# A change to a kernel

A Trainium2 kernel in raw Bass. Each change is traced through the code before it is run; then its result is given, and at the end why.

## The inputs

From the reference program:

~~~python
D_MODEL = 1024
BATCH = 1
SEQ = 256
DEPTH = 1
GRID_W = 64
CTX_LEN = 256
A_HEADS = 8
A_HEAD_DIM = 64
D_A = A_HEADS * A_HEAD_DIM
LORA_W = 64
LORA_A = 64
LORA_G = 128
B_HEADS = 8
B_HEAD_DIM = 64
D_B = B_HEADS * B_HEAD_DIM
WIN_H = 8
WIN_W = 16
N_EXPERTS = 16
N_GROUPS = 4
EXPERTS_PER_GROUP = N_EXPERTS // N_GROUPS
TOP_K = 2
D_EXPERT = 512
RMS_EPS = 1e-6
GN_EPS = 64e-5
IN_SPLITS = (D_A, D_A, D_A, 2 * LORA_W, 2 * LORA_A, LORA_G, D_B, D_B, D_B, D_MODEL, D_MODEL)
IN_COLS = sum(IN_SPLITS)
IN_OFFSETS = tuple(int(o) for o in np.cumsum(IN_SPLITS)[:-1])
DEPTH_2 = 2
HEAD_DIM = 64
POOL_WIDTH = D_MODEL // 4
POOL_WINDOWS = (2, 4, 8, 16)
N_POOL_GROUPS = len(POOL_WINDOWS)
POOL_GC = POOL_WIDTH // N_POOL_GROUPS
ATTN_WIDTH = D_MODEL - POOL_WIDTH
N_ATTN_HEADS = ATTN_WIDTH // HEAD_DIM
DIL_PATTERNS = ((128, 1), (512, 4), (2048, 16))
HEADS_PER_PATTERN = N_ATTN_HEADS // len(DIL_PATTERNS)
ROT_DIM = HEAD_DIM // 4
ROPE_THETA = 500000.0
BLK = 128
PLE_DIM = 256
def setup_inputs(seed=0):
    out = dict(first_inputs(seed))
    for name, value in second_inputs(seed + 1).items():
        if name != "x":
            out[name + "_2"] = value
    return out
def setup_inputs(seed=0):
    import zlib
    import numpy as np
    out = dict(_drawn_inputs(seed))
    spreads = {}
    factors = {'rw_w_lora_b': 5.422,
     'rw_k_k': 2.828,
     'rw_k_a': 3.783,
     'rw_ln_g': 3.91,
     'rw_ln_b': 7.392,
     'na_q_g': 8.0,
     'na_k_g': 8.0,
     'na_rpb': 3.584,
     'norm1_2': 5.631,
     'pool_scale_2': 5.9,
     'norm2_2': 8.029,
     'norm3_2': 200.0,
     'final_norm_2': 21.448,
     'p_2': 4.937,
     'w_gate_2': 7.021,
     'w_ple_2': 4.935}
    for name, (base, spread) in spreads.items():
        noise = np.random.default_rng([zlib.crc32(name.encode()), seed]).standard_normal(out[name].shape)
        drawn = base * np.exp(spread * noise) if base else spread * noise
        out[name] = jnp.asarray(drawn.astype(out[name].dtype))
    for name, factor in factors.items():
        out[name] = (out[name] * factor).astype(out[name].dtype)
    return out
~~~

## The kernel

This version passes the check below. Parts that the changes do not touch are left out, as marked.

~~~python
from contextlib import ExitStack
import itertools
import concourse.bass as bass
from concourse import mybir
F32 = mybir.dt.float32
F32R = mybir.dt.float32r
I32 = mybir.dt.int32
ALU = mybir.AluOpType
ACT = mybir.ActivationFunctionType
AX = mybir.AxisListType.X
P = 128
KB = 1024
def two_block_kernel(nc, a, out):
    T, D = a["x"].shape[1], a["x"].shape[2]
    KT = D // P
    NT = T // P
    DA = a["rw_w0"].shape[2]
    HD = 64
# ... lines 19 to 158 left out
        before = sum(1 for m in range(n) if raw_unit(m) == raw_unit(n))
# ... lines 160 to 178 left out
        ins = act.activation(high_of(n)[:, ps], raw_of(n)[:, ps], ACT.Copy)
# ... lines 180 to 185 left out
        ins = dve.tensor_tensor(low_of(n)[:, ps], raw_of(n)[:, ps], high_of(n)[:, ps].bitcast(F32),
                                ALU.subtract)
# ... lines 188 to 1663 left out
    slotk = rtr.take("slotk", [P, NT, E])
# ... lines 1665 to 1679 left out
    slot1 = lr.take("slot1", [P, P])
# ... lines 1681 to 1683 left out
    pickd = lr.take("pickd", [P, NT, 2 * P], F32R)
# ... lines 1685 to 1700 left out
    X = {"fdone": s_macc, "fwh": s_mps, "fwl": s_mev, "gat": s_mread, "gaA": s_mrows, "gaV": s_mcolp, "hT": s_mask,
         "acc": s_yb, "tH": s_sig, "tL": s_rz, "G": s_unit, "mask": s_x, "cnt": s_bias[0], "idx": s_modw[3],
         "slots": s_gst[0], "rows": s_gst[1], "zrow": s_rt, "coll": s_qg, "u": sem("last_product_half"),
         "zero": sem("zero_row_made")}
    XB = {"fdone": N_MOD - 4, "fwh": N_MOD - 4, "fwl": N_MOD - 4, "gat": 4, "gaA": 4, "gaV": 5, "hT": 4, "acc": NT,
          "tH": 1, "tL": 1, "G": NW, "mask": 32, "cnt": 16 * 2 * H, "idx": 16, "slots": 64, "rows": 64, "zrow": 16,
          "coll": 64, "u": 0, "zero": 0}
    x_raw, x_raw0 = s_modw[0:NSLOT], (16 * (1 + (N_MOD - 4) // 2), 16 * (1 + (N_MOD - 4) // 2), 16)
    x_out, x_out0 = (s_rtd, s_bias[1]), (16, 16 * 2 * H)
    def since(name, n):
        return XB[name] + n
# ... lines 1712 to 1724 left out
    def merge_pool(pool):
# ... lines 1726 to 1739 left out
        pool.iota(slot1[:, :], pattern=[[1, P]], base=1, channel_multiplier=0, allow_small_or_imprecise_dtypes=True)
# ... lines 1741 to 1893 left out
            dve.tensor_scalar(n2st[:, 2 + t:3 + t], n2st[:, t:t + 1], 1.0 / D, EPS, ALU.mult, ALU.add
                              ).then_inc(s_var, 1)
            dve.wait_ge(s_sqrt, 2 + t)
            dve.reciprocal(n2st[:, 6 + t:7 + t], n2st[:, 4 + t:5 + t])
            dve.drain()
            dve.scalar_tensor_tensor(out=htok[:, t, :], in0=xres[:, t, :], scalar=n2st[:, 6 + t:7 + t],
                                     in1=sc2[:, :], op0=ALU.mult, op1=ALU.mult)
            dve.drain()
        else:
            dve.tensor_tensor(htok[:, t, :], htok[:, t, :], sh2[:, :], ALU.add).then_inc(s_h, 1)
    def h2low_vector(dve, j):
        dve.wait_ge(s_hH, NU_T + j + 1)
        dve.tensor_tensor(hdst(act2L, j), bank3(j), hdst(act2H, j).bitcast(F32), ALU.subtract).then_inc(s_hL, 1)
    def route_vector(dve):
        x1_vector(dve, 1, 0)
        norm2_vector(dve, 0, 1)
        x1_vector(dve, 1, 1)
        norm2_vector(dve, 0, 2)
        norm2_vector(dve, 1, 1)
        norm2_vector(dve, 1, 2)
        for j in range(4):
            h2low_vector(dve, j)
        split_low(dve, n_w3(0))
        dve.wait_ge(M["scoT"], 1)
        dve.wait_ge(M["rank"], 1)
        dve.tensor_copy(sco[:, :, :], psum[:, 6, 0:NT * E].rearrange("p (t e) -> p t e", t=NT))
        dve.drain()
        step = lambda i: dve.drain()
        step(dve.tensor_tensor(sel[:, :, :], sco[:, :, :], rbias[:, :].unsqueeze(1).to_broadcast([P, NT, E]),
                               ALU.add))
        s4 = sel[:, :, :].rearrange("p t (g e) -> p (t g) e", e=GE)
        dve.tensor_tensor(pair[:, :, 0:3], s4[:, :, 0:3], s4[:, :, 1:4], ALU.add)
        dve.tensor_tensor(pair[:, :, 3:5], s4[:, :, 0:2], s4[:, :, 2:4], ALU.add)
        step(dve.tensor_tensor(pair[:, :, 5:6], s4[:, :, 0:1], s4[:, :, 3:4], ALU.add))
        step(dve.tensor_reduce(gs4[:, :, :].rearrange("p t g -> p (t g)"), pair[:, :, :], AX, ALU.max))
        def first_max(mask, vals, ranks, n):
            tmp = tmpr[:, :, 0:n]
            step(dve.tensor_reduce(mx1[:, :], vals, AX, ALU.max))
            step(dve.tensor_tensor(tmp, vals, bc(mx1[:, :], n), ALU.is_equal))
            step(dve.tensor_tensor(tmp, tmp, ranks, ALU.mult))
            step(dve.tensor_reduce(mx1[:, :], tmp, AX, ALU.max))
            step(dve.tensor_tensor(mask, ranks, bc(mx1[:, :], n), ALU.is_equal))
        first_max(gmask[:, :, :], gs4[:, :, :], rank4[:, :, :], NG)
        g16 = gmask[:, :, :].rearrange("p t g -> p (t g)")
        s16 = s4
        step(dve.tensor_tensor(s16, s16, bc(g16, GE), ALU.mult))
        step(dve.tensor_scalar(g16, g16, -NEG, NEG, ALU.mult, ALU.add))
        step(dve.tensor_tensor(s16, s16, bc(g16, GE), ALU.add))
        first_max(oh[:, 0, :, :], sel[:, :, :], rank16[:, :, :], E)
        step(dve.scalar_tensor_tensor(out=sel[:, :, :].rearrange("p t e -> p (t e)"),
                                      in0=oh[:, 0, :, :].rearrange("p t e -> p (t e)"), scalar=4 * NEG,
                                      in1=sel[:, :, :].rearrange("p t e -> p (t e)"),
                                      op0=ALU.mult, op1=ALU.add))
        first_max(oh[:, 1, :, :], sel[:, :, :], rank16[:, :, :], E)
        dve.tensor_tensor(picked[:, :, :], oh[:, 0, :, :], oh[:, 1, :, :], ALU.add)
        dve.drain().then_inc(X["mask"], 1)
        step(dve.tensor_tensor(gate[:, :, :], picked[:, :, :], sco[:, :, :], ALU.mult))
        step(dve.tensor_reduce(mx1[:, :], gate[:, :, :], AX, ALU.add))
        step(dve.reciprocal(mx1[:, :], mx1[:, :]))
        step(dve.tensor_tensor(gate[:, :, :], gate[:, :, :], bc(mx1[:, :], E), ALU.mult))
        order_vector(dve)
    def by_place(x):
        return x.unsqueeze(1).to_broadcast([P, E, E])
    def order_vector(dve):
        def step(ins):
            dve.drain()
        dve.wait_ge(X["cnt"], since("cnt", 1))
        step(dve.scalar_tensor_tensor(out=keys[:, :], in0=psum[:, 5, 0:E], scalar=float(E), in1=rev[:, :],
                                      op0=ALU.mult, op1=ALU.add))
        step(dve.tensor_tensor(perm[:, :, :], by_place(keys[:, :]), bc(keys[:, :], E), ALU.is_gt))
        step(dve.tensor_reduce(rank[:, :], perm[:, :, :], AX, ALU.add))
        step(dve.tensor_tensor(perm[:, :, :], by_place(rank[:, :]), bc(eid[:, :], E), ALU.is_equal))
        step(dve.tensor_tensor(tmpe[:, :, :], perm[:, :, :], by_place(eid[:, :]), ALU.mult))
        step(dve.tensor_reduce(keys[:, :], tmpe[:, :, :], AX, ALU.add))
        dve.tensor_copy(idxi[:, :], keys[:, :])
        dve.drain().then_inc(X["idx"], 1)
        step(dve.tensor_copy(posn[:, :, :], psum[:, 5, E:3 * E].rearrange("p (t e) -> p t e", t=NT)))
        step(dve.scalar_tensor_tensor(out=posv[:, :, :], in0=posn[:, :, :], scalar=1.0, in1=picked[:, :, :],
                                      op0=ALU.add, op1=ALU.mult))
        for t in range(NT):
# ... lines 1974 to 1979 stand in the diff
        for t in range(NT):
# ... lines 1981 to 1986 stand in the diff
        step(dve.tensor_tensor(perm[:, :, :], perm[:, :, :], bc(startp[:, :], E), ALU.mult))
        step(dve.tensor_reduce(base_r[:, :], perm[:, :, :].rearrange("p r e -> p e r"), AX, ALU.add))
        over_t = lambda x: x.unsqueeze(1).to_broadcast([P, NT, E])
        step(dve.tensor_tensor(posn[:, :, :], posn[:, :, :], over_t(base_r[:, :]), ALU.add))
        step(dve.tensor_tensor(posn[:, :, :], posn[:, :, :], over_t(keys[:, :]), ALU.mult))
        for c in range(2):
            step(dve.tensor_tensor(posv[:, :, :], oh[:, c, :, :], posn[:, :, :], ALU.mult))
            step(dve.tensor_reduce(rowf[:, NT * c:NT * c + NT], posv[:, :, :], AX, ALU.add))
            step(dve.tensor_tensor(posv[:, :, :], oh[:, c, :, :], gate[:, :, :], ALU.mult))
            step(dve.tensor_reduce(gsel[:, NT * c:NT * c + NT], posv[:, :, :], AX, ALU.add))
        step(dve.tensor_scalar(rowf[:, :], rowf[:, :], none, None, ALU.add))
        dve.tensor_copy(rowi[:, :], rowf[:, :])
        dve.drain().then_inc(X["rows"], 1)
    def route_tensor(pe):
        for j in range(4):
            t, half = j // 2, j % 2
            pe.wait_ge(s_h, NU_T // 2 + t + 1)
            for c in range(4):
                i = pe.transpose(psum[:, j, P * c:P * (c + 1)],
                                 htok[:, t, P * (4 * half + c):P * (4 * half + c + 1)], ident[:, :])
            i.then_inc(s_hT, 1)
        n = L2 * 3 * KT
        pe.wait_ge(B["g_in"], 16 * 3 * L2)
        pe.transpose(psum[:, 5, 0:n], grow[:, :], ident[0:n, 0:n]).then_inc(B["gT"], 1)
        pe.wait_ge(s_hL, NU_T + 4)
        pe.wait_ge(M["rL"], 1)
        for k in range(KT):
            i = three_pass(pe, psum[0:E, 4, 0:T], rwH[:, k, :], rwL[:, k, :], act2H[:, k, :], act2L[:, k, :],
                           k == 0, k == KT - 1)
        i.then_inc(M["logit"], 1)
    PLW = 256
    WINS = (2, 4, 8, 16)
    AW = D - PLW
    H2 = AW // HD
    DIL = (1, 4, 16)
    STEPS_BACK = 128
    ZW = PLW + 3 * AW
    RH = HD // 4 // 2
    c2 = Region(free_off + 51 * KB + 512, FREE - 51 * KB - 512)
    band = c2.take("band", [P, 4, NT, T])
    cmask = c2.take("cmask", [P, 3, 3 * P])
    cs_t = c2.take("cs_t", [P, 2, NT, RH])
    invf = c2.take("invf", [P, RH])
    posi = c2.take("posi", [P, NT], I32)
    posf = c2.take("posf", [P, NT])
    ang = c2.take("ang", [P, NT, RH])
    kint = c2.take("kint", [P, NT, RH], I32)
    kflt = c2.take("kflt", [P, NT, RH])
    g2r = Region(gap2, 8 * KB)
    cnt = g2r.take("cnt", [P, 4, T])
    mskr = Region(free_off + 16 * KB, 4 * KB)
    dint = mskr.take("dint", [P, 3 * P], I32)
    dand = mskr.take("dand", [P, 3 * P], I32)
    C = {name: sem("c2_" + name) for name in ("vec", "done", "sin", "pos_in", "ang", "iota", "cnt")}
    def steps_pool(pool):
        pool.wait_ge(X["gat"], since("gat", 4 * len(GROUPS)))
        pool.iota(dint[:, 0:P], pattern=[[-1, P]], base=2 * T, channel_multiplier=1)
        pool.iota(dint[:, P:3 * P], pattern=[[-1, 2 * P]], base=2 * T + P, channel_multiplier=1)
        for i in range(RH):
            pool.memset(invf[:, i:i + 1], float(500000.0 ** (-2.0 * i / (2 * RH))))
        pool.drain().then_inc(C["iota"], 1)
        for t in range(NT):
            pool.dma_start(posi[:, t:t + 1], a["positions_2"][0, P * t:P * (t + 1)].unsqueeze(1)
                           ).then_inc(C["pos_in"], 16)
    def counts_pool(pool):
        pool.wait_ge(s_wdone, n_w3(max(i for i in LISTED if not small(i))) + 1)
        pool.iota(cnt[:, :, :], pattern=[[0, 4], [1, T]], base=1, channel_multiplier=0,
                  allow_small_or_imprecise_dtypes=True)
        pool.drain().then_inc(C["iota"], 1)
    def masks_pool(pool):
        pool.wait_ge(C["vec"], 1)
        for g in range(3):
            for t, k in ((0, slice(0, P)), (1, slice(P, 3 * P))):
                m = cmask[:, g, k]
                n = P * (t + 1)
                pool.affine_select(out=m, in_=m, compare_op=ALU.is_ge, fill=NEG, base=P * t,
                                   pattern=[[-1, n]], channel_multiplier=1)
                pool.drain()
                pool.affine_select(out=m, in_=m, compare_op=ALU.is_ge, fill=NEG,
                                   base=STEPS_BACK * DIL[g] - P * t, pattern=[[1, n]], channel_multiplier=-1)
# ... lines 2067 to 2091 left out
    def masks_vector(dve):
        dve.wait_ge(C["iota"], 1)
        for g in range(3):
# ... lines 2095 to 2097 left out
            dve.tensor_scalar(cmask[:, g, :], dand[:, :], 0, None, ALU.is_equal)
# ... lines 2099 to 2137 left out
    GROUPS = ((1, 2, 3), (5, 6, 7), (8, 9, 10), (11, 12, 13))
    GATHERED_AT = {2: 1, 6: 2, 9: 3}
    LIST_MADE_AT = {3: 2, 7: 3}
    def group_of(i):
        return next(g for g, steps in enumerate(GROUPS) if i in steps)
    def column_of(i):
        return HD * (GROUPS[group_of(i)].index(i) - 1) if small(i) else 0
# ... lines 2145 to 2148 left out
    def small(i):
        return listed(i) and slots_of(i) <= HD
    def nth_list(i):
        return LISTED.index(i) + 1
    def outs_before(b, n):
        return sum(2 if small(x) else 1 for x in LISTED if nth_list(x) % 2 == b and nth_list(x) < n)
    def larger_before(i):
        return sum(1 for x in range(i) if not small(x))
    def place(i):
        return PLACES[i]
    def slots_of(i):
        return slots_at(place(i))
# ... lines 2161 to 2166 left out
    for i in LISTED:
        if small(i):
            unsplit.update((n_w1(i), n_w3(i), n_w2(i)))
    used = {u: last_user(u, H0) for u in range(2 * NSLOT)}
    for n in range(H0, NM + 3 * E):
        ends = n >= NM + 3 * E - 2
        free = [u for u in used if not ends or u // 2 == n % NSLOT]
        r = min(free, key=lambda u: (used[u], u))
        h = None if n in unsplit else max((u for u in free if u != r and (ends or used[u] <= n - 2)),
                                          key=lambda u: (used[u], -u))
        placed[n] = r, h
        used[r] = n
        if h is not None:
            used[h] = n
    def half_free(q, m, h):
        if h == 0 and m >= H0:
            q.wait_ge(X["fdone"], since("fdone", m - H0 + 1))
        else:
            q.wait_ge(s_wdone, m + 1)
    def first_half_sem(n):
        u = raw_unit(n)
        return odd_first_in[u // 2] if u % 2 else x_raw[u // 2]
    def load_halves(sp, n, src):
        k = src.shape[1]
        dst = raw_of(n)[:, :].rearrange("p (k n) -> p k n", n=src.shape[2])
        for h in range(2):
            half_free(sp, last_user(raw_unit(n), n), h)
            ks = slice(k // 2 * h, k // 2 * (h + 1))
            sp.dma_start(dst[:, ks, :], src[:, ks, :]).then_inc(panel_sem(n) if h else first_half_sem(n), 16)
    def half_loaded(q, n, h):
        if h == 0:
            u = raw_unit(n)
            before = sum(1 for m in range(H0, n) if raw_unit(m) == u)
            q.wait_ge(first_half_sem(n), (ODD_IN0 if u % 2 else x_raw0[u // 2]) + 16 * (before + 1))
        else:
            panel_here(q, n)
    def high_half(act, n, h):
        if n in unsplit:
            return
        half_loaded(act, n, h)
        half_free(act, last_user(high_unit(n), n), h)
        ps = part(h, 2, 4096)
        act.activation(high_of(n)[:, ps], raw_of(n)[:, ps], ACT.Copy).then_inc(s_wh if h else X["fwh"], 1)
    def low_half(dve, n, h):
        if n in unsplit:
            return
        if h == 0:
            dve.wait_ge(X["fwh"], since("fwh", splits(n) - H0 + 1))
        else:
            dve.wait_ge(s_wh, splits(n) + 1)
        ps = part(h, 2, 4096)
        dve.tensor_tensor(low_of(n)[:, ps], raw_of(n)[:, ps], high_of(n)[:, ps].bitcast(F32),
                          ALU.subtract).then_inc(s_wl if h else X["fwl"], 1)
    def both_high(act, n):
        high_half(act, n, 0)
        high_half(act, n, 1)
    def both_low(dve, n):
        low_half(dve, n, 0)
        low_half(dve, n, 1)
    def half_here(pe, n, h):
        if n in unsplit:
            half_loaded(pe, n, h)
        elif n < H0 or h == 1:
            pe.wait_ge(s_wl, splits(n) + 1)
        else:
            pe.wait_ge(X["fwl"], since("fwl", splits(n) - H0 + 1))
    def moe_sync(sp):
        def fixed(name):
            return a[name][0][0].rearrange("(k p) n -> p k n", p=P)
        def chosen(name, e):
            return a[name][0][bass.ds(e, 1)].rearrange("o (k p) n -> p (o k) n", p=P)
        load_panel(sp, n_w1(0), fixed("moe_w1"))
        load_panel(sp, n_w3(0), fixed("moe_w3"))
        load_panel(sp, n_w2(0), fixed("moe_w2"))
        sp.wait_ge(X["idx"], since("idx", 1))
        before = None
        for i in range(1, E):
            j = place(i)
            e = sp.value_load(idxi[0:1, j:j + 1], min_val=0, max_val=E - 1)
            load_halves(sp, n_w1(i), chosen("moe_w1", e))
            if i > 1:
                load_halves(sp, n_w2(i - 1), chosen("moe_w2", before))
            load_halves(sp, n_w3(i), chosen("moe_w3", e))
# ... lines 2250 to 2257 stand in the diff
            for t in range(NT):
                ins = pool.tensor_scalar(pickd[:, t, c:c + n], slot1[:, 0:n], slotk[:, t, j:j + 1], None,
                                         ALU.is_equal)
        ins.then_inc(X["G"], 1)
    def lists_pool(pool):
        pool.memset(startp[:, :], 0.0)
        pool.drain()
        for i in LISTED:
            pool.memset(startp[:, place(i):place(i) + 1], float(row_of(i) - (ROWS - 1)))
        pool.wait_ge(s_h, NU_T // 2 + 2)
        pool.drain()
        pool.memset(ybuf[0][0:1, :], 0.0).then_inc(X["zero"], 1)
# ... lines 2270 to 2276 stand in the diff
                list_pool(pool, LIST_MADE_AT[i])
            if i == STEPS_AT:
                steps_pool(pool)
            if i == COUNTS_AT:
                counts_pool(pool)
                masks_pool(pool)
            n, b, to = slots_of(i), nth_list(i) % 2, slice(row_of(i), row_of(i) + slots_of(i))
            pool.wait_ge(X["acc"], since("acc", i + 1))
            if small(i):
                for g in range(2):
                    pool.dma_start(yrows[to, PW * g:PW * (g + 1)], ybuf[b][HD * g:HD * g + n, 0:PW]
                                   ).then_inc(x_out[b], 16)
            else:
                pool.dma_start(yrows[to, :], ybuf[b][0:n, :]).then_inc(x_out[b], 16)
        pool.wait_ge(X["rows"], since("rows", 1))
        pool.wait_ge(X["zrow"], since("zrow", 16))
        for b in range(2):
            pool.wait_ge(x_out[b], x_out0[b] + 16 * outs_before(b, NLIST + 1))
        for c in range(TOPK * NT):
            pool.indirect_dma_start(out=coll[:, c, :], out_offset=None, in_=yrows[:, :],
                                    in_offset=bass.IndirectOffsetOnAxis(ap=rowi[:, c:c + 1], axis=0)
                                    ).then_inc(X["coll"], 16)
    def tokens_high(act):
        for t in range(NT):
            act.wait_ge(s_h, NU_T // 2 + t + 1)
            act.activation(htH[:, t, :], htok[:, t, :], ACT.Copy).then_inc(X["tH"], 1)
    def tokens_low(dve, t):
        dve.wait_ge(X["tH"], since("tH", t + 1))
        dve.wait_ge(s_hT, NU_T + 4)
        dve.tensor_tensor(htL[:, t, :], htok[:, t, :], htH[:, t, :].bitcast(F32), ALU.subtract).then_inc(X["tL"], 1)
    def gather_banks(g):
        return (6, 7, 0, 1) if g == 0 else (5, 6, 7, 1)
    def gather_split(g):
        return 2 if g == 0 else 3
    def gather_tensor(pe, g, b0, b1):
        if b0 == 0:
            pe.wait_ge(X["G"], since("G", g + 1))
            pe.wait_ge(X["tL"], since("tL", NT))
        for b in range(b0, b1):
            for x in range(2):
                k = 2 * b + x
                for t in range(NT):
                    for w, ht in enumerate((htH, htL)):
                        ins = pe.matmul(psum[:, gather_banks(g)[b], 2 * P * x:2 * P * (x + 1)],
                                        ht[:, t, P * k:P * (k + 1)], pickd[:, t, :],
                                        start=(t, w) == (0, 0), stop=(t, w) == (NT - 1, 1))
            ins.then_inc(X["gat"], 1)
    def later_gather_tensor(pe, g, i):
        pe.wait_ge(X["acc"], since("acc", i))
        gather_tensor(pe, g, 0, 4)
    def gather_out(g, h):
        banks = gather_banks(g)[gather_split(g) * h:][:gather_split(g)]
        return psum[:, banks[0]:banks[-1] + 1, :].rearrange("p b (k n) -> p (b k) n", k=2)
    def gather_blocks(g, h):
        return slice(2 * gather_split(g), KT) if h else slice(0, 2 * gather_split(g))
    def gather_scalar(act, g, h):
        act.wait_ge(X["gat"], since("gat", 4 * g + (4 if h else gather_split(g))))
        act.activation(gact[:, gather_blocks(g, h), 0, :], gather_out(g, h)[:, :, 0:P], ACT.Copy
                       ).then_inc(X["gaA"], 1)
    def gather_vector(dve, g, h):
        ks = gather_blocks(g, h)
        dve.wait_ge(X["gaA"], since("gaA", 2 * g + h + 1))
        dve.tensor_tensor(gact[:, ks, 1, :], gather_out(g, h)[:, :, 0:P], gact[:, ks, 0, :].bitcast(F32),
                          ALU.subtract)
        dve.tensor_copy(gsmall[g % 2][:, ks, :], gather_out(g, h)[:, :, P:2 * P]).then_inc(X["gaV"], 1)
    def later_gather_scalar(act, g):
        for h in range(2):
            gather_scalar(act, g, h)
    def later_gather_vector(dve, g):
        for h in range(2):
            gather_vector(dve, g, h)
    def rows_of(i, k, t):
        if listed(i):
            return gact[:, k, 0, 0:slots_of(i)], gact[:, k, 1, 0:slots_of(i)]
        ts = slice(P * t, P * (t + 1))
        return act2H[:, k, ts], act2L[:, k, ts]
    def panel_of(n, k):
        if n in unsplit:
            return None, None
        return tuple(w[:, :].rearrange("p (k n) -> p k n", k=k) for w in (high_of(n), low_of(n)))
# ... lines 2357 to 2360 left out
    def inner_tensor(pe, i, n, bank, after=None):
        wh, wl = panel_of(n, KT)
        raw = raw_of(n)[:, :].rearrange("p (k n) -> p k n", k=KT)
        for k in range(KT):
            if k % (KT // 2) == 0:
                half_here(pe, n, k // (KT // 2))
            if small(i):
                x = gsmall[group_of(i) % 2][:, k, column_of(i):column_of(i) + HD]
                ins = both_halves(pe, bank, x, raw[:, k, :], PW // 2, k == 0, k == KT - 1)
            for t in range(0 if small(i) else tiles_of(i)):
# ... lines 2371 to 2378 left out
    def gate_tensor1(pe, i, after=None):
        if i > 0:
            pe.wait_ge(M["silu"], i)
        if i > 0:
            pe.wait_ge(X["gaV"], since("gaV", 2 * gathers_before(i)))
        inner_tensor(pe, i, n_w1(i), 0, after=after)
# ... lines 2385 to 2389 left out
    def counts_tensor(pe):
        pe.wait_ge(X["mask"], since("mask", 1))
# ... lines 2392 to 2397 left out
    def turn_hidden(pe, i, t, n):
        pe.wait_ge(M["hid"], n)
        for c in range(2 if small(i) else 4):
            m = P if small(i) else rows_in(i)
# ... lines 2402 to 2408 left out
    def outer_tensor(pe, i):
# ... lines 2410 to 2413 left out
        if i > 0:
            pe.wait_ge(X["acc"], since("acc", i))
        for k in range(4):
            if k % 2 == 0:
                half_here(pe, n, k // 2)
            if small(i):
                ins = both_halves(pe, 4, hidF[:, k, :], raw[:, k, :], PW, k == 0, k == 3)
            for t in range(0 if small(i) else tiles_of(i)):
# ... lines 2422 to 2429 left out
    def moe_tensor(pe):
# ... lines 2431 to 2437 left out
        pe.wait_ge(X["gaV"], since("gaV", 1))
# ... lines 2439 to 2463 left out
        pe.wait_ge(X["acc"], since("acc", E - 1))
# ... lines 2465 to 2479 left out
    def silu_scalar(act, i):
# ... lines 2481 to 2484 left out
        if small(i):
            m, w = P, PW // 2
        act.activation(sgt[0:m, 0:n, 0:w], psum[0:m, 0:n, 0:w], ACT.Silu).then_inc(M["silu"], 1)
    def hidden_scalar(act, i):
        if small(i):
            return
        for t in range(tiles_of(i)):
            act.wait_ge(X["hT"], since("hT", turned(i) + t + 1))
# ... lines 2493 to 2495 left out
    def rows_scalar(act, i):
        act.wait_ge(s_wdone, n_w2(i) + 1)
        nth, b, m = nth_list(i), nth_list(i) % 2, slots_of(i)
        if nth == 2:
            act.wait_ge(X["zrow"], since("zrow", 16))
        if nth > 2:
            act.wait_ge(x_out[b], x_out0[b] + 16 * outs_before(b, nth))
        if small(i):
# ... lines 2504 to 2507 left out
    def moe_scalar(act):
# ... lines 2509 to 2532 left out
        for t in range(NT):
            act.wait_ge(X["hT"], since("hT", turned(E - 1) + t + 1))
# ... lines 2535 to 2537 left out
    def product_vector(dve, i):
        m, n, w = rows_in(i), tiles_of(i), PW
        if small(i):
# ... lines 2541 to 2545 left out
    def hidden_vector(dve, i):
        if small(i):
            dve.wait_ge(X["hT"], since("hT", turned(i) + 1))
# ... lines 2549 to 2556 left out
    def gate_of(i, t):
        return gate[:, t, 0:1] if i == 0 else gater[:, t, place(i):place(i) + 1]
# ... lines 2559 to 2568 left out
    def collect_vector(dve):
        dve.wait_ge(X["coll"], since("coll", 16 * TOPK * NT))
# ... lines 2571 to 2576 left out
    def moe_vector(dve):
# ... lines 2578 to 2609 left out
        dve.wait_ge(X["u"], since("u", 1))
# ... lines 2611 to 3485 left out
~~~

## The check

Each version is built for the chip and then run in the instruction-level simulator with its race detector on. The run must end, and the outputs must be finite and agree with the reference within bounds. A version can fail by a data race, a semaphore race, a deadlock, NaN or inf, wrong values, a read of memory that it has not written, or a refusal by the build. The simulator fills memory that was never written with NaN and refuses most reads of bytes that still belong to an earlier tile.

## Change 1, to the kernel above

~~~diff
--- before.py
+++ after.py
@@ -1974,6 +1974,13 @@
             step(dve.tensor_tensor(tmpe[:, :, :], perm[:, :, :], by_place(posv[:, t, :]), ALU.mult))
             step(dve.tensor_reduce(slotk[:, t, :], tmpe[:, :, :], AX, ALU.add))
         dve.drain().then_inc(X["slots"], 1)
+        for i in GROUPS[0]:
+            j, n = place(i), HD if small(i) else P
+            c = P + column_of(i) if small(i) else 0
+            for t in range(NT):
+                ins = dve.tensor_scalar(pickd[:, t, c:c + n], slot1[:, 0:n], slotk[:, t, j:j + 1], None,
+                                        ALU.is_equal)
+        ins.then_inc(X["G"], 1)
     def rows_vector(dve):
         def step(ins):
             dve.drain()
@@ -1981,6 +1988,7 @@
             step(dve.tensor_tensor(tmpe[:, :, :], perm[:, :, :], by_place(gate[:, t, :]), ALU.mult))
             step(dve.tensor_reduce(gater[:, t, :], tmpe[:, :, :], AX, ALU.add))
         none = float(ROWS - 1)
+        dve.wait_ge(X["zero"], since("zero", 1))
         step(dve.tensor_scalar(keys[:, :], rank[:, :], 2.5, None, ALU.is_gt))
         step(dve.scalar_tensor_tensor(out=keys[:, :], in0=rank[:, :], scalar=E - 1.5, in1=keys[:, :],
                                       op0=ALU.is_lt, op1=ALU.mult))
@@ -2250,8 +2258,7 @@
             before = e
         load_halves(sp, n_w2(E - 1), chosen("moe_w2", before))
     def list_pool(pool, g):
-        if g >= 1:
-            pool.wait_ge(X["gat"], since("gat", 4 * g))
+        pool.wait_ge(X["gat"], since("gat", 4 * g))
         for i in GROUPS[g]:
             j, n = place(i), HD if small(i) else P
             c = P + column_of(i) if small(i) else 0
@@ -2270,7 +2277,6 @@
         pool.wait_ge(X["zero"], since("zero", 1))
         pool.dma_start(yrows[ROWS - 1:ROWS, :], ybuf[0][0:1, :]).then_inc(X["zrow"], 16)
         pool.wait_ge(X["slots"], since("slots", 1))
-        list_pool(pool, 0)
         list_pool(pool, 1)
         for i in LISTED:
             if i in LIST_MADE_AT:
~~~

### Trace

1. The hunks in order.
   - `order_vector`: DVE now writes `pickd` for `GROUPS[0]`, reading `slot1` and `slotk`, and increments `X["G"]`.
   - `rows_vector`: a new DVE wait on `X["zero"]`.
   - `list_pool`: the wait on `X["gat"]` becomes unconditional.
   - `lists_pool`: `list_pool(pool, 0)` is removed.

2. Names and trips of the new loop. `GROUPS`, `place`, `small` and `column_of` are defined below `order_vector`, but they are closure names looked up at the call; `counts_pool` uses `small` the same way. With `GROUPS[0] = (1, 2, 3)`, a large i gives n=128, c=0. Small i=2 gives n=64, c=128; small i=3 gives n=64, c=192. That fills columns 0..255 for t=0 and t=1, exactly the expressions in `list_pool`, so `pe.matmul(... pickd[:, t, :] ...)` meets the same written columns.

3. Operand legality. `tensor_scalar` takes one SBUF tensor and a `[P, 1]` pointer scalar; the Trainium skill allows such a scalar on the Vector engine. All operands start at partition 0, and the output is F32R with values 0 or 1. DVE already uses `ALU.is_equal` in `tensor_scalar` for `cmask`. No PSUM is involved.

4. Is `slotk` complete when DVE reads it? The last `tensor_reduce(slotk[:, t, :], ...)` passes through `step`, which drains, and `dve.drain().then_inc(X["slots"], 1)` follows. The read after write on the same engine is covered.

5. Does DVE know that `slot1` is written? The writer is `pool.iota(slot1[:, :], ...)` in `merge_pool`, formerly consumed by Pool itself. DVE has `dve.wait_ge(M["rank"], 1)` early in `route_vector`. The line that increments `M["rank"]` is left out, so whether it comes after this iota is not visible. `X["zero"]` would cover it, but that wait stands later, in `rows_vector`. Nothing printed shows a missing edge or proves one; this remains the main uncertainty.

6. `pickd`'s earlier occupants. Before the change Pool wrote it after `s_h` and `X["slots"]`, both incremented by DVE (`norm2_vector`, `order_vector`). DVE now writes after its own same points in program order, with the drain between. What Pool waited for inside `merge_pool` is left out; that part could differ.

7. The count of `X["G"]`. The base is NW. The DVE increment gives NW+1, and `gather_tensor` for g=0 waits `since("G", 1)`. Can Pool's increment meet that wait instead? `list_pool(pool, 1)` waits `since("gat", 4)` = 8, reached only after PE's four gather increments, which follow PE's wait on G. So NW+2 comes after NW+1. Groups 2 and 3 wait `gat` at 12 and 16 before their increments. One increment is complete before the next in every trip.
   The increment sits on the last of six `tensor_scalar` instructions; the engine is in order and its completion covers the earlier ones, as the DVE queue is strict FIFO.

8. Overwriting `pickd` for group 1. Pool's write follows `gat` at 8, so PE has read group 0's matrix and DVE's write is behind that chain. Since g is now 1 or more at every call, dropping `if g >= 1` alters nothing.

9. What else did the removed Pool call order? `startp` is written by Pool memsets and read by DVE in `bc(startp[:, :], E)`. The old chain was Pool's G, PE's `gat`, ACT's `gaA`, then DVE. With G coming from DVE, that edge disappears. The new wait on `X["zero"]` replaces it: after the startp memsets there is `pool.drain()`, then `pool.memset(ybuf[0][0:1, :], 0.0).then_inc(X["zero"], 1)`. The wait precedes the first use of `startp`, so that read is covered.
   The zeroed `ybuf[0]` row is protected separately: the first list uses b=1, and `rows_scalar` for nth 2 waits `X["zrow"]`.

10. Could the new wait hang? `zero` requires Pool to pass `s_h` at `NU_T // 2 + 2`, which DVE reaches in `norm2_vector` before `order_vector`. It does not depend on `X["slots"]`, `G` or `gat`. Both DVE and Pool wait for 1 on a semaphore with base 0 and one printed increment. The printed lines contain no cycle.

11. Weighing. The riskiest new access is DVE's read of `slot1`, whose printed guard is the wait on `M["rank"]`, with its increment out of view. Semaphore counts, columns and `startp` all close on printed lines. The forecast is that the version passes, with a data race on `slot1` as the alternative.

Verdict before the run: it passes the check (chance of passing: 76 in 100).

### Result

The version passed the check. It also gave the right result on a Trainium2 chip.

## Why change 1 passed

A near version failed with a data race:

~~~text
RaceCondition: Single-core race (core 0)
READ(startp_292) without proper synchronization with prior op WRITE(startp_292) which is Pool instruction #176, but this READ is only synchronized with Pool instructions through #171.
Prior Instruction I-1389 :  PL Memset out=[dt.float32@startp_292_set:[[16, 128], [1, 16]]] mode=Const constant=0 
Current Instruction I-4459 : DVE TensorTensor out=[dt.float32@perm_291_set:[[256, 128], [1, 256]]] in=[dt.float32@perm_291_set:[[256, 128], [1, 256]], dt.float32@startp_292_set:[[16, 128], [1, 16], [0, 16]]] op=AluOpType.mult 
~~~

From that version to this one:

~~~diff
--- before.py
+++ after.py
@@ -1989,4 +1989,5 @@
             step(dve.tensor_reduce(gater[:, t, :], tmpe[:, :, :], AX, ALU.add))
         none = float(ROWS - 1)
+        dve.wait_ge(X["zero"], since("zero", 1))
         step(dve.tensor_scalar(keys[:, :], rank[:, :], 2.5, None, ALU.is_gt))
         step(dve.scalar_tensor_tensor(out=keys[:, :], in0=rank[:, :], scalar=E - 1.5, in1=keys[:, :],
~~~

The place most likely to break is DVE's read of `startp` in `rows_vector`. Pool writes it with `pool.memset(startp[:, :], 0.0)` and the per-place memsets in `lists_pool`. Before the change, group 0's `X["G"]` came from Pool after those memsets, so a path through PE's `X["gat"]` and the gather could likely order them before DVE; the call order in `moe_vector` is left out. Now DVE itself raises group 0's `X["G"]`, so that path no longer carries Pool's progress.

The near version shows the loss. Its message pairs Pool memset I-1389 (`constant=0`, Pool instruction #176) with DVE multiply I-4459, which is synchronized only through #171. The sole differing line is `dve.wait_ge(X["zero"], since("zero", 1))`. The increment it awaits sits on the `ybuf[0]` memset, after the `startp` memsets and a `pool.drain()`, and the wait stands before the `bc(startp[:, :], E)` read. The rule, from the message, is that a read must be synchronized with the prior write on another engine.

`X["G"]` keeps its counts: Pool's next increment waits for `X["gat"]` at 8, which PE reaches only after DVE's increment.

The trace in hindsight. The forecast was right. Step 9 decided it: it found the `startp` edge lost with Pool's `G` and the `X["zero"]` wait that restores it. Step 11 put `slot1` as the riskiest access, but the near run failed on `startp`. 

Steps 5 and 6 rested on left-out lines: the increment of `M["rank"]` and the earlier part of `merge_pool`. Step 2's small and large cases and step 9's old chain also depend partly on lines not printed. The pass settles, for the simulator, that DVE's reads of `slot1` and writes of `pickd` are ordered; the given chip run returned the right result.

To carry over. When a producer's work and its semaphore increment move to another engine, list the other buffers whose readers were ordered only through the old increment, and check that each has a wait on an increment that follows the write and precedes the read.
